# A change to a kernel

A Trainium2 kernel in raw Bass. Each change is traced through the code before it is run; then its result is given, and at the end why.

## The inputs

From the reference program:

~~~python
D_MODEL = 1024
BATCH = 1
SEQ = 256
DEPTH = 2
CHUNK = 64
N_A_LAYERS = DEPTH // 2
N_B_LAYERS = DEPTH - N_A_LAYERS
MIX_WIDTH = D_MODEL
MEM_TOKENS = 256
MEM_HEADS = 4
MEM_WIDTH = D_MODEL // 4
MEM_HEAD_DIM = MEM_WIDTH // MEM_HEADS
A_WIDTH = MIX_WIDTH - MEM_WIDTH
A_HEADS = 4
A_HEAD_DIM = A_WIDTH // A_HEADS
A_CONV = 4
B_HEAD_DIM = 64
B_HEADS = A_WIDTH // B_HEAD_DIM
B_WIDTH = B_HEADS * B_HEAD_DIM
BAND_CHUNKS = 9
BAND = BAND_CHUNKS * CHUNK
KV_PAD = BAND - CHUNK
MAX_REL = 128
REL_SIZE = MAX_REL + CHUNK
D_FF = ((8 * D_MODEL // 3 + 127) // 128) * 128
FFN_CONV = 3
A_IN = 4 * A_WIDTH + 2 * A_HEADS + MEM_WIDTH
B_IN = B_WIDTH + MEM_WIDTH
EPS = 1e-6
GRID_W = 64
CTX_LEN = 256
NA_HEADS = 8
NA_HEAD_DIM = 64
NA_WIDTH = NA_HEADS * NA_HEAD_DIM
NA_KH = 8
NA_KW = 16
HG_HEADS = 4
HG_KEY_DIM = 128
HG_VAL_DIM = 128
HG_KEY = HG_HEADS * HG_KEY_DIM
HG_VAL = HG_HEADS * HG_VAL_DIM
HG_CHUNK = 32
D_FF_2 = 2816
CONV_W = 3
N_EVEN = (DEPTH + 1) // 2
N_ODD = DEPTH // 2
def setup_inputs(seed=0):
    out = dict(first_inputs(seed))
    for name, value in second_inputs(seed + 1).items():
        if name != "x":
            out[name + "_2"] = value
    return out
def setup_inputs(seed=0):
    import zlib
    import numpy as np
    out = dict(_drawn_inputs(seed))
    spreads = {}
    factors = {'a_conv_b': 6.293,
     'ffn_conv_b': 3.687,
     'norm_mix_w_2': 4.556,
     'norm_ffn_w_2': 5.873,
     'na_rpb_2': 8.0,
     'hg_lb_logits_2': 8.0,
     'hg_norm_w_2': 8.0,
     'od_conv_b_2': 64.0,
     'ffn_conv_b_2': 8.0,
     'final_norm_w_2': 8.228}
    for name, (base, spread) in spreads.items():
        noise = np.random.default_rng([zlib.crc32(name.encode()), seed]).standard_normal(out[name].shape)
        drawn = base * np.exp(spread * noise) if base else spread * noise
        out[name] = __import__('jax').numpy.asarray(drawn.astype(out[name].dtype))
    for name, factor in factors.items():
        out[name] = (out[name] * factor).astype(out[name].dtype)
    return out
~~~

## The kernel

This version passes the check below. Parts that the changes do not touch are left out, as marked.

~~~python
import concourse.bass as bass
from concourse import mybir
from contextlib import ExitStack
FP = mybir.dt.float32
FR = mybir.dt.float32r
U32 = mybir.dt.uint32
ACT = mybir.ActivationFunctionType
ALU = mybir.AluOpType
AXX = mybir.AxisListType.X
P = 128
D = 1024
KB = D // P
T = 256
# ... lines 14 to 17 left out
NEG = -1e30
MH, MD = 4, 192
BH = 12
HGH = 4
# ... lines 22 to 28 stand in the diff
    for n, name in enumerate(order):
        if name == "ada":
            out.append((f"{prefix}{order[:n].count(name)}", 1, "ada", None))
# ... lines 32 to 38 stand in the diff
STREAM = [
    ("mk0", 1, "fm", "ctx"), ("mv0", 1, "tm", "ctx"),
    ("a_qm", 1, "fm", "lat"), *beside(A_BESIDE, None), ("a_qk", 4, "fm", "lat"), ("a_o", 3, "fm", "lat"),
    ("ada_a", 8, "ada", None), ("mk1", 1, "fm", "ctx"), ("mv1", 1, "tm", "ctx"), ("a_out", 4, "fm", "mix"), ("ffn0", 3 * NI, "ffn", "lat"),
    ("kv_k0", 1, "fm", "lat"), ("b_qm", 1, "fm", "lat2"), *beside(B_BESIDE, "ada_b"),
    ("b_out2", 2, "fm", "mix"), ("ffn1", 3 * NI, "ffn", "lat"),
    ("e_ff0", 1, "fm2", "both"), ("e_fb0", 1, "fm2", "both"), ("e_hq0", 1, "fm", "lat"), ("e_hi0", 1, "tm2", "both"),
    ("e_ff1", 1, "fm2", "both"), ("ada_h0", 3, "ada", None),
    ("e_hg0", 1, "fm", "lat"), ("e_hq1", 1, "fm", "lat"), ("ada_h1", 3, "ada", None),
    ("e_fb1", 1, "fm2", "both"), ("ada_h2", 3, "ada", None),
# ... lines 49 to 55 stand in the diff
class Job:
    def __init__(self, unit, kind, half, src, number, banked):
        self.unit, self.kind, self.half, self.src = unit, kind, half, src
        self.number, self.banked = number, banked
def plan():
    jobs, unit, number, banked, last, ada, seen, split = {}, 0, 0, 0, [], {}, 0, [0]
    for name, units, kind, src in STREAM:
        out = []
        if kind == "ada":
            ada[name] = seen
            seen += units
        for u in range(units):
            for half in range(2 if kind.endswith("2") else 1):
                fills = kind != "ada" and not (kind == "ffn" and ffn_kind(u) == "down")
                out.append(Job(unit + u, kind, half, src, number, banked if fills else None))
                number += kind != "ada"
                banked += fills
            last.append(number)
            split.append(split[-1] + (kind != "ada"))
        jobs[name] = out
        unit += units
    return jobs, unit, last, ada, split
# ... lines 78 to 81 left out
JOBS, NU, LAST, ADA, SPLIT = plan()
JOBS["b_out"] = JOBS["b_out0"] + JOBS["b_out1"] + JOBS["b_out2"]
B_BEGUN = {n: (6, 7, 0, 1, 2, 3, 4) for n in range(2)}
MODS = [(n, j) for n in ADA for j in JOBS[n]]
# ... lines 86 to 91 left out
H_ADA = ADA["ada_h0"]
def pieces_beside(order, prefix):
    out = {}
    for n, name in enumerate(order):
# ... lines 96 to 107 stand in the diff
               ("fin_w2", 8), ("a_conv", 60), ("a_head", 6), ("ffn_conv", 4 * NI * 8), ("od_conv", 32),
               ("ada_b", 96), ("hg_lb", 16), ("hg_w", 4), ("cc", 16), ("gate_b", 8)]:
    VECS[_n] = (_at, _w)
# ... lines 111 to 119 left out
def build(nc, io, out):
    JN = JOBS
    with ExitStack() as ctx:
# ... lines 123 to 210 left out
        hg = area(7168, HGH, T)
# ... lines 212 to 240 left out
        L = [psum("L0"), psum("L1")]
        Dn = [psum(f"D{i}") for i in range(4)]
        M0 = psum("M0")
        N0 = psum("N0")
        ident = cn("ident")
        m_rows = M0[:, T:512]
        ada_row = sb("ada_row", [P, T])
        m_cols = M0[:, 0:192].rearrange("p (a b) -> p a b", b=2)
        def tile(h, qb, q, k, w, v, mix, bufs, bias=None, needs=None):
            pr = (h % 2) * 64
            return dict(w=w, pr=pr, qb=qb, mix=mix + h // 2, bias=bias, v=v, p=bufs[0], needs=needs,
# ... lines 252 to 261 left out
        T_A = memory_tiles(0, qm, (a_p, a_t), "a_qm")
        T_B = memory_tiles(1, bqm, (b_p, b_t), "b_qm") + \
            [tile(h, qb, bq, lambda p, c, w: bk[p, c, 0:w], P * (qb + 1),
                  [bv[:, kb, h * 64:h * 64 + 64] for kb in range(qb + 1)], 0, (b_p, b_t),
                  band[:, h, P * qb:P * qb + P * (qb + 1)].unsqueeze(1), f"b_q{h // 4}")
             for h, qb in paired(BH)]
        T_N = [tile(h, qb, nq, lambda p, c, w: nk[c][p, 0:w], 512,
                    [nv[:, kb, h * 64:h * 64 + 64] for kb in range(4)], 0, (n_p, n_t),
# ... lines 270 to 276 stand in the diff
        unit_hi = sem("unit_hi")
        job_done, job_evac = sem("job_done"), sem("job_evac")
        out_done = sem("out_done")
        dve_step, act_step = sem("dve_step"), sem("act_step")
        R = {n: sem(n) for n in (
            "ones_set", "sc_clear", "cc_ready", "rows_clear", "ada_out", "ada_turned", "ctx_hi", "ctx_lo", "sq_done", "ss_done", "rv_done", "rs_done", "t_done",
            "h_hi_done", "h_lo_done", "rs_turn", "ctx_t", "sg_done", "v1_done", "rs1_done", "x_ready", "mod_ready", "q_silu", "o_sig",
# ... lines 284 to 289 left out
        MIX = {"memA": 2, "ml": 4, "memB": 6, "B": 12, "hg": 16, "na": 20, "od": 24}
# ... lines 291 to 305 left out
        def _(sp):
            for v in range(RING):
                sp.dma_start(raw[v][:], io["units"][v]).then_inc(raw_full[v], 16)
            whole = NU // RING
            with sp.Fori(1, whole) as g:
                for r in range(RING):
                    sp.wait_ge(raw_used[r], g)
                    sp.dma_start(raw[r][:], io["units"][bass.ds(RING * g + r, 1)].rearrange("a p n -> (a p) n")) \
                        .then_inc(raw_full[r], 16)
            for v in range(whole * RING, NU):
                sp.wait_ge(*used(v - RING))
                sp.dma_start(raw[v % RING][:], io["units"][v]).then_inc(raw_full[v % RING], 16)
# ... lines 318 to 322 left out
        def _(gp):
# ... lines 324 to 335 left out
            gp.wait_ge(R["at_o"], len(T_A) + 8)
# ... lines 337 to 339 left out
            gp.wait_ge(R["mix_lo_done"], MIX["hg"])
            gp.dma_start(nbias, io["nax"]).then_inc(ld["nbias"], 16)
        @block.scalar
        def _(act):
# ... lines 344 to 350 left out
            def rows_out():
                name, j = MODS[copied[0]]
                if copied[0] % 4 == 3:
# ... lines 354 to 356 left out
                    A.activation(ada_row[:], m_rows, ACT.Copy).then_inc(R["ada_out"], 1)
# ... lines 358 to 401 left out
            def attention(tl, t0, g0, banks, beside={}, after={}, extra={}):
                pairs = len(tl) // 2
                SB_, PT_, OB = banks
                for s in range(pairs + 3):
                    if s < pairs:
                        for i in (2 * s, 2 * s + 1):
                            a, g = tl[i], t0 + i
                            act.wait_ge(R["at_max"], g + 1)
                            if g >= 4:
                                act.wait_ge(R["at_tp"], g - 3)
                            A.activation(a["p"][g % 4][:, 0:a["w"]], SB_[g % len(SB_)][:, 0:a["w"]], ACT.Exp,
                                         bias=small[g % 4][:, 0:1], scale=1.0 if a["bias"] is None else -1.0,
                                         accum_out=small[g % 4][:, 1:2]) \
                                .then_inc(R["at_exp"], 1)
                    for i in (2 * s, 2 * s + 1):
                        kind, j = beside.get(i, (None, None))
                        if kind == "ada":
                            rows_out()
                        elif kind == "part":
                            upto(j[3])
                        elif kind == 0:
                            upto(j.unit + 2)
                        if i in extra:
                            extra[i]()
                        kind, j = beside.get(i - 2, (None, None))
                        if kind == 1 and j in after:
                            act.wait_ge(job_evac, j.banked + 1)
                            after[j]()
                    if 0 <= s - 2 < pairs and s % 2:
                        gg = (s - 2) // 2
                        act.wait_ge(R["at_o"], t0 + 4 * gg + 4)
                        A.activation(mix_hi[:, tl[4 * gg]["mix"], :], OB[(g0 + gg) % 2], ACT.Copy) \
                            .then_inc(R["mix_hi_done"], 1)
                    if 0 <= s - 1 < pairs:
                        a, g = tl[2 * s - 2], t0 + 2 * s - 2
                        w = a["w"]
                        if g >= 2:
                            act.wait_ge(R["at_o"], g)
                        if w <= T:
                            act.wait_ge(R["at_tp"], g + 2)
                            A.activation(a["t"][:, :, 0:w], Dn[2][:].rearrange("p (a b) -> p a b", b=T)[:, :, 0:w], ACT.Copy) \
                                .then_inc(R["at_pt"], 2)
                        else:
                            for c in range(2):
                                act.wait_ge(R["at_tp"], g + c + 1)
                                A.activation(a["t"][c], PT_[c], ACT.Copy).then_inc(R["at_pt"], 1)
# ... lines 448 to 491 left out
            A.activation(h_hi[:, :, T:512], t[:], ACT.Copy).then_inc(R["ctx_hi"], 1)
# ... lines 493 to 511 left out
            attention(T_A, 0, 0, NARROW, BESIDE_A, {JOBS[f"a_qk{n}"][0]: (lambda n=n: q_silu(n, None)) for n in range(2)})
# ... lines 513 to 525 left out
            for h in range(MH + 1):
# ... lines 527 to 534 left out
                if h:
# ... lines 536 to 539 left out
                    A.activation(m_sq[:, 0, :], Dn[2][:, 0:T], ACT.Square).then_inc(R["ml_sq"], 1)
                    A.activation(m_sq[pr:pr + 64, 1, :], Dn[2][pr:pr + 64, T:512], ACT.Square) \
# ... lines 542 to 579 left out
            A.activation(lb[:, 0:2], lb[:, 0:2], ACT.Exp).then_inc(R["lb_exp"], 1)
            def ctx_hi(k):
                act.wait_ge(R["mod_ready"], 1)
# ... lines 583 to 589 stand in the diff
                square(x, n)
                rows_hi(lambda k: vc("ffn_g", KB + k), n)
            jobs("b_out", b_rows)
# ... lines 593 to 613 left out
            for e in range(2 * HGH + 2):
# ... lines 615 to 618 left out
                if 0 < e <= 2 * HGH:
# ... lines 620 to 622 left out
                    A.activation(s_kt.rearrange("p a b -> p (a b)"), Dn[1][:], ACT.Copy).then_inc(R["hg_kdt"], 1)
# ... lines 624 to 636 left out
                if e == 2 * HGH:
                    upto(JOBS["e_nq"][0].unit + 1)
# ... lines 639 to 644 left out
                if e == 3:
                    of("e_hg0")
                    silu(hg[:, 0:2, :])
# ... lines 648 to 653 left out
                if e == 6:
                    of("e_hg1")
                    silu(hg[:, 2:4, :])
                if e >= 2 and e % 2 == 0:
                    h = e // 2 - 1
                    act.wait_ge(R["hg_o"], e)
                    A.activation(hf[1][:, h, 0:T], N0[:, 0:T], ACT.Copy).then_inc(R["hg_sq"], 1)
                    A.activation(hf[0][:, h, 0:T], N0[:, 0:T], ACT.Square).then_inc(R["hg_sq"], 1)
# ... lines 662 to 664 left out
                    A.activation(rs[:], var[:], ACT.Sqrt).then_inc(R["hg_rs"], 1)
                    act.wait_ge(R["hg_h"], h + 1)
                    A.activation(mix_hi[:, 4 + h, :], hf[0][:, h, T:512], ACT.Copy).then_inc(R["mix_hi_done"], 1)
# ... lines 668 to 674 stand in the diff
            apply(lambda k: mod[:, 0, 24 + k, 0:1])
            ffn("ffn2", 2, ACT.Gelu)
            stat(x, ffn_parts(2))
            act.wait_ge(R["mod_ready"], 3)
# ... lines 679 to 695 left out
        def _(dve):
# ... lines 697 to 712 left out
            def bank(j):
                return L[j.banked % 2]
# ... lines 715 to 723 left out
            def stat(dim=D):
                dve.wait_ge(R["ss_done"], stats[0] + 1)
                stats[0] += 1
                step(V.tensor_scalar(var[:], N0[:, 0:T], 1.0 / dim, EPS, ALU.mult, ALU.add))
# ... lines 728 to 773 left out
            def attention(tl, t0, g0, mixbase, banks, beside={}, evac=None, after={}):
                pairs = len(tl) // 2
                SB_, PT_, OB = banks
                for s in range(pairs + 2):
                    fillers = [(i, *beside.get(i, (None, None))) for i in (2 * s, 2 * s + 1)]
                    if s < pairs:
                        for i in (2 * s, 2 * s + 1):
                            a, g = tl[i], t0 + i
                            dve.wait_ge(R["at_sc"], g + 1)
                            b = SB_[g % len(SB_)][:, 0:a["w"]]
                            if a["bias"] is None:
                                V.tensor_reduce(small[g % 4][:, 0:1], b, AXX, ALU.max, negate=True) \
                                    .then_inc(R["at_max"], 1)
                            else:
                                b = b.rearrange("p (a b) -> p a b", b=a["bias"].shape[-1])
                                V.tensor_tensor_reduce(b, b, a["bias"], -1.0, 3e38, ALU.add, ALU.min,
                                                       small[g % 4][:, 0:1]).then_inc(R["at_max"], 1)
                        for i in (2 * s, 2 * s + 1):
                            a, g = tl[i], t0 + i
                            dve.wait_ge(R["at_exp"], g + 1)
                            step(V.reciprocal(small[g % 4][:, 2:3], small[g % 4][:, 1:2]))
                            sync()
                            p = a["p"][g % 4][:, 0:a["w"]]
                            V.tensor_scalar(p, p, small[g % 4][:, 2:3], None, ALU.mult).then_inc(R["at_nrm"], 1)
                    for i, kind, j in fillers:
                        if kind == "part":
                            upto(j[3])
                        elif kind == 0:
                            upto(j.unit + 2)
                    for i, kind, j in fillers:
                        if kind == 1:
                            dve.wait_ge(job_done, j.number + 1)
                            evac[j](bank(j)).then_inc(job_evac, 1)
                        if i in after:
                            after[i]()
                    if 0 <= s - 2 < pairs and s % 2:
                        gg = (s - 2) // 2
                        m = tl[4 * gg]["mix"]
                        dve.wait_ge(R["mix_hi_done"], mixbase + gg + 1)
                        V.tensor_tensor(mix_lo[:, m, :], OB[(g0 + gg) % 2], mix_hi[:, m, :].bitcast(FP),
                                        ALU.subtract).then_inc(R["mix_lo_done"], 1)
# ... lines 815 to 829 left out
            def ffn(name, f, offsets, gate=None, scaled=True, g=None):
# ... lines 831 to 893 left out
                for n in range(4):
# ... lines 895 to 898 left out
                    if gate is None:
                        dst = x[:, 2 * n:2 * n + 2, :]
                        part = f_y if n % 2 else f_g
                        step(V.tensor_tensor(part, pair(Dn[n][:]), over_rows(rs[:]), ALU.mult))
                        sync()
                        V.tensor_tensor(dst, dst, part, ALU.add).then_inc(R["x_ready"], 1)
# ... lines 905 to 921 left out
            dve.wait_ge(R["ctx_hi"], 1)
# ... lines 923 to 964 left out
            def gate_columns():
# ... lines 966 to 972 left out
                V.memset(m_rows, 0.0).then_inc(R["rows_clear"], 1)
# ... lines 974 to 977 left out
            attention(T_A, 0, 0, 0, NARROW, BESIDE_A, stores, {2: gate_bias})
# ... lines 979 to 987 left out
            def weight_logs(h):
                dve.wait_ge(R["ml_s"], h + 1)
                step(V.tensor_copy(m_em[h % 2], Dn[1][:, T:512]))
                step(V.tensor_scalar(m_arg[:, 0:T], Dn[1][:, 0:T], g_col[:, 0, h:h + 1], 0.0, ALU.add, ALU.min))
                V.tensor_scalar(m_arg[:, T:T + P], Dn[1][:, P:T], g_col[:, 1, h:h + 1], 0.0, ALU.add, ALU.min) \
                    .then_inc(R["ml_arg"], 1)
            def weigh(h):
                dve.wait_ge(R["ml_mask"], 2 * h + 2)
                V.scalar_tensor_tensor(m_p, Dn[0][:, 0:384], MD ** -0.5, m_e, ALU.mult, ALU.mult) \
                    .then_inc(R["ml_p"], 1)
            def numerator(h):
# ... lines 999 to 1003 left out
                step(V.scalar_tensor_tensor(m_d, Dn[3][:, 0:T], -1.0, m_em[h % 2], ALU.mult, ALU.max))
                sync()
                step(V.scalar_tensor_tensor(m_d, Dn[3][:, 0:T], 1.0, m_d, ALU.mult, ALU.max))
# ... lines 1007 to 1009 left out
                step(V.scalar_tensor_tensor(ao[:, full, :], Dn[2][:, 0:T], vc("a_head", full), ao[:, full, :],
                                            ALU.mult, ALU.mult))
                step(V.scalar_tensor_tensor(ao[hp, half, :], Dn[2][hp, T:512], vc("a_head", half)[hp],
                                            ao[hp, half, :], ALU.mult, ALU.mult))
            def variance(h):
                dve.wait_ge(R["ml_ss"], h + 1)
                sync()
                V.scalar_tensor_tensor(m_v[:, h, :], N0[:, 0:T], 1.0 / MD, m_d2, ALU.mult, ALU.add) \
# ... lines 1018 to 1042 left out
            for i in range(2):
                b3 = slice(3 * i, 3 * i + 3)
                dve.wait_ge(R["ml_h"], 4 * i + 4)
                dve.wait_ge(R["mix_hi_done"], MIX["memA"] + i + 1)
                V.tensor_tensor(mix_lo[:, b3, :], m_hm[:, b3, :], mix_hi[:, b3, :].bitcast(FP), ALU.subtract) \
                    .then_inc(R["mix_lo_done"], 1)
            def modulation(layer, c0, c1, ready, gains, fin=None):
                dve.wait_ge(R["ada_turned"], 6 * layer + c1 // 8)
                bias = vc("ada_b", 48 * layer + c0, c1 - c0).unsqueeze(2).to_broadcast([P, c1 - c0, 2])
                step(V.tensor_tensor(mod[:, layer, c0:c1, :], m_cols[:, 48 * layer + c0:48 * layer + c1, :], bias, ALU.add))
                sync()
                for slot, blk, c, name, at in gains:
                    step(V.scalar_tensor_tensor(gain[:, slot, :], mod[:, layer, blk:blk + KB, c], 1.0,
                                                vc(name, at, KB), ALU.add, ALU.mult))
                sync()
                if fin is not None:
                    step(V.tensor_tensor(gain[:, fin, :], gain[:, fin, :], vc("fin_g", 0, KB), ALU.mult))
                    sync()
                V.tensor_copy(mod_mark[:], ones[:, 0:1]).then_inc(R["mod_ready"], 1)
                dve.wait_ge(R["mod_ready"], ready)
            jobs("mk1", to_mkv(1, 0))
            stat()
            modulation(0, 0, 16, 1, [(0, 8, 1, "mix_w2", 0), (1, 8, 0, "mix_w2", 0)], fin=1)
# ... lines 1066 to 1086 left out
            step(V.tensor_copy(rs_col[:], Dn[2][:, 0:2]))
# ... lines 1088 to 1099 left out
            def ctx_rows(k):
                if k >= 2:
                    c = k - 2
                    dve.wait_ge(R["h_hi_done"], rounded[0] + c + 1)
                    V.scalar_tensor_tensor(h_lo[:, c, T:512], ctx_t[c % 2], mod[:, 0, c, 1:2],
                                           h_hi[:, c, T:512].bitcast(FP), ALU.add, ALU.subtract).then_inc(R["h_lo_done"], 1)
                    dve.wait_ge(R["h_lo_done"], rounded[0] + c + 1)
                if k < KB:
                    dve.wait_ge(ld["ctx"], 32)
                    dve.wait_ge(R["rs_done"], 2)
                    V.scalar_tensor_tensor(ctx_t[k % 2], ctxx[:, k, :], gain[:, 0, k:k + 1], rs2, ALU.mult, ALU.mult) \
# ... lines 1111 to 1117 stand in the diff
            residual("b_out", g=lambda k: vc("ffn_g", KB + k))
            ffn("ffn1", 1, CAUSAL3, scaled=False)
            dve.wait_ge(R["lb_exp"], 1)
            step(V.tensor_tensor(lb[:, 3], lb[:, 0], lb[:, 1], ALU.add))
            sync()
            step(V.reciprocal(lb[:, 3], lb[:, 3]))
            sync()
# ... lines 1125 to 1131 stand in the diff
            sync()
            step(V.scalar_tensor_tensor(var[:], N0[:, T:512], 1.0 / D, v1, ALU.mult, ALU.add))
            sync()
# ... lines 1135 to 1164 left out
            def mask(e):
# ... lines 1166 to 1168 left out
                V.copy_predicated(s_am[e % 2], chunk_mask[e % 2].bitcast(U32), Dn[0][:, 0:T]) \
                    .then_inc(R["hg_am"], 1)
            def decays(e):
                d = e % 2
                dve.wait_ge(R["hg_g"], e + 1)
                order = (lambda ap: ap[:, ::-1]) if d else (lambda ap: ap)
                V.tensor_tensor_scan(order(s_b[d]), order(resets[d]), order(s_b[d]), 0.0, ALU.mult, ALU.add) \
# ... lines 1176 to 1179 left out
                end = c3[:, :, 0:1] if d else c3[:, :, CH - 1:CH]
                cend = s_b[d][:, T:T + 1] if d else s_b[d][:, 511:512]
                step(V.tensor_tensor(s_bd[d][:, 0:T].rearrange("p (c n) -> p c n", n=CH),
                                     end.to_broadcast([P, NCH, CH]), c3, ALU.subtract))
                V.tensor_tensor(s_bd[d][:, T:512], cend.to_broadcast([P, T]), s_b[d][:, T:512], ALU.subtract) \
                    .then_inc(R["hg_bd"], 1)
            def states(e):
# ... lines 1187 to 1190 left out
                step(V.tensor_copy(s_st[:, chunks[0], :], Dn[1][:, 0:P]))
                sync()
                for a, b in zip(chunks[:-1], chunks[1:]):
                    ins = V.scalar_tensor_tensor(s_st[:, b, :], s_st[:, a, :], s_dec[e % 2][:, a:a + 1],
                                                 Dn[2 + a // 4][:, (a % 4) * P:(a % 4) * P + P], ALU.mult, ALU.add)
# ... lines 1196 to 1209 left out
            for n in range(2):
# ... lines 1211 to 1213 left out
                homes[JOBS[f"e_hg{n}"][0]] = hg[:, 2 * n:2 * n + 2, :]
# ... lines 1215 to 1226 left out
            for i in range(1, passes + 3):
                if i < passes:
                    forget(i)
                if i >= 4 and i % 2 == 0:
# ... lines 1231 to 1236 left out
                    V.tensor_tensor(hf[0][:, h, T:512], hf[1][:, h, 0:T], hg[:, h, :], ALU.mult) \
# ... lines 1238 to 1244 left out
                if i >= 4 and i % 2 == 0:
                    dve.wait_ge(R["mix_hi_done"], MIX["B"] + h + 1)
                    V.tensor_tensor(mix_lo[:, 4 + h, :], hf[0][:, h, T:512], mix_hi[:, 4 + h, :].bitcast(FP),
                                    ALU.subtract).then_inc(R["mix_lo_done"], 1)
                if i >= 3 and i % 2:
                    h = (i - 3) // 2
                    dve.wait_ge(R["hg_ss"], h + 1)
                    step(V.tensor_scalar(var[:], N0[:, T:512], 1.0 / P, EPS, ALU.mult, ALU.add))
# ... lines 1253 to 1259 left out
                    upto(H_BESIDE[i][-1].unit)
                if i == passes:
                    upto(JOBS["e_nq"][1].unit)
                if i % 2 == 0 and i < passes:
                    values(i // 2)
            upto(JOBS["e_nq"][0].unit + 1)
# ... lines 1266 to 1275 stand in the diff
            apply(lambda k: gain[:, 2, k:k + 1], shift=lambda k: mod[:, 0, 24 + k, 0:1])
            ffn("ffn2", 2, CENTRED3, lambda k: mod[:, 0, 40 + k, 0:1])
            stat()
# ... lines 1279 to 1284 left out
            def short_conv(n):
                dve.wait_ge(job_evac, JOBS["o_cu"][2 * n + 1].banked + 1)
                at = VECS["od_conv"][0] + 8 * n
                if n:
                    dve.wait_ge(R["mix_lo_done"], MIX["na"] + n)
# ... lines 1290 to 1293 left out
            def short_lo(n):
                dve.wait_ge(R["mix_hi_done"], MIX["na"] + n + 1)
                V.tensor_tensor(mix_lo[:, 2 * n:2 * n + 2, :], ocv, mix_hi[:, 2 * n:2 * n + 2, :].bitcast(FP),
                                ALU.subtract).then_inc(R["mix_lo_done"], 1)
            for n, j in enumerate(JOBS["o_cu"]):
# ... lines 1299 to 1304 left out
                elif n:
# ... lines 1306 to 1314 left out
        def _(pe):
# ... lines 1316 to 1321 left out
            def job(j, first=False, h_base=None, mixed=None, parts=(0, 1), order=range(KB), mid=None, begin=True, end=True):
                s = j.unit % RING
                w = [r[s][:].rearrange("p (k n) -> p k n", n=256) for r in (whi, wlo)]
                rows = (mix_hi, mix_lo) if j.src == "mix" else (h_hi, h_lo)
                c0, cw = {"lat": (0, T), "lat2": (T, T), "mix": (0, T), "ctx": (T, T), "both": (0, 512)}[j.src]
                if 0 in parts and begin:
                    pe.wait_ge(*used(j.unit))
                    if j.banked >= 2:
                        pe.wait_ge(job_evac, j.banked - 1)
                b = L[j.banked % 2]
                halves = (0,) if j.kind == "fm2" else parts
                def product(part, k, start, stop):
                    if j.kind in ("fm", "ffn"):
                        dst = b[:, part * T:part * T + T]
                        W = [q[:, k, part * P:part * P + P] for q in w]
                        H = [q[:, k, c0:c0 + cw] for q in rows]
                    elif j.kind == "fm2":
                        dst = b[:]
                        W = [q[:, k, j.half * P:j.half * P + P] for q in w]
                        H = [q[:, k, :] for q in rows]
                    else:
                        dst = b[:, part * 256:part * 256 + 256]
                        at = (c0 if j.kind == "tm" else j.half * T) + part * P
                        W = [q[:, k, at:at + P] for q in rows]
                        H = [q[:, k, :] for q in w]
                    return mm3(dst, W, H, start, stop)
                if first:
                    for n, k in enumerate(order):
                        if h_base is not None:
                            pe.wait_ge(R["h_lo_done"], h_base + k + 1)
                        if mixed is not None:
                            pe.wait_ge(R["mix_lo_done"], mixed(k))
                        for part in halves:
                            ins = product(part, k, begin and n == 0 and part == 0, end and n == len(order) - 1)
                        if mid and n == 5:
                            mid()
                else:
                    for part in halves:
                        for k in range(KB):
                            ins = product(part, k, k == 0, k == KB - 1)
                if 1 in parts and end:
                    ins.then_inc(job_done, 1)
            def jobs(name, fresh=False, after={}, mixed=None, order=range(KB), mid=None, begun={}):
                for n, j in enumerate(JOBS[name]):
                    rest = [k for k in order if k not in begun.get(n, ())]
                    job(j, n in begun or n == 0 and (fresh or mixed is not None), h_in[0] if fresh else None, mixed,
                        order=rest, mid=mid, begin=n not in begun)
# ... lines 1369 to 1372 left out
            def turn(n):
                pe.wait_ge(R["ada_out"], n + 1)
                for c in range(2):
                    ins = mm(m_cols[:, 8 * n + c:8 * n + 8:2, :], ada_row[:, c * P:c * P + P], cn("fold"), start=True, stop=True)
                ins.then_inc(R["ada_turned"], 1)
            def modulate(n, first=False):
                v, u = MODS[n][1].unit, n % 4
                if u == 0 and not first:
                    turn(n // 4 - 1)
                pe.wait_ge(raw_full[v % RING], 16 * (v // RING + 1))
                for i in range(2):
                    for g in range(4):
                        k = 2 * g + i
                        ins = mm(m_rows[32 * g:32 * g + 8, :], sc[:, k, 6 - 2 * u:14 - 2 * u],
                                 raw[v % RING][:, k * 256:k * 256 + 256], start=i == 0 and u == 0, stop=i == 1 and u == 3)
                ins.then_inc(raw_used[v % RING], 1)
            def sums(i):
                pe.wait_ge(R["sq_done"], 4 * stats[0] + i + 1)
                for k in (2 * i, 2 * i + 1):
                    ins = mm(N0[:, 0:T], ones[:, 0:P], sq[:, k, :], start=k == 0, stop=k == KB - 1)
# ... lines 1393 to 1401 left out
            def residual(name, mixed, order=range(KB), late=False, begun={}):
                if name == "e_out":
                    pe.wait_ge(R["mix_lo_done"], MIX["na"])
                jobs(name, after={1: lambda: sums(0), 2: lambda: sums(1)}, mixed=mixed, order=order, begun=begun)
                if not late:
                    last_sums()
            def attention(tl, t0, g0, mixbase, banks, beside={}, after={}, mixed=None):
                pairs = len(tl) // 2
                SB_, PT_, OB = banks
                for s in range(pairs + 2):
# ... lines 1412 to 1417 left out
                                pe.wait_ge(job_evac, stored(a["needs"]))
                            mm(SB_[g % len(SB_)][:, 0:a["w"]], a["q"], a["k"], start=True, stop=True) \
                                .then_inc(R["at_sc"], 1)
# ... lines 1421 to 1427 stand in the diff
                            job(j, parts=(kind,))
                        if i in after:
                            after[i]()
# ... lines 1431 to 1454 left out
            def boundary_sums(i):
                pe.wait_ge(R["sq_done"], 4 * stats[0] + i + 1)
                for k in (2 * i, 2 * i + 1):
                    mm(N0[:, 0:T], ones[:, 0:P], sq[:, k, :], start=k == 0, stop=k == KB - 1, skip_group_check=True)
                pe.wait_ge(R["sg_done"], 2 * i + 2)
                for k in (2 * i, 2 * i + 1):
                    ins = mm(N0[:, T:512], ones[:, 0:P], sg[:, k, :], start=False, stop=k == KB - 1, skip_group_check=True)
# ... lines 1462 to 1464 left out
            def ffn(name, f, mid=None, behind=sums):
                jl = JOBS[name]
                j0, u0, b0 = jl[0].number, jl[0].unit, jl[0].banked
                def chunk(r, i, which):
# ... lines 1469 to 1471 left out
                    b = L[(b0 + which) % 2]
                    w = [q[s][:].rearrange("p (k n) -> p k n", n=256) for q in (whi, wlo)]
                    for part in range(2):
                        for k in range(KB):
                            ins = mm3(b[:, part * T:part * T + T], [q[:, k, part * P:part * P + P] for q in w],
                                      [q[:, k, 0:T] for q in (h_hi, h_lo)], k == 0, k == KB - 1)
                    ins.then_inc(job_done, 1)
                def down(r, i, first=False):
# ... lines 1480 to 1483 left out
                    for kt in range(2):
                        for c in range(KB):
                            ins = mm3(Dn[c // 2][:, (c % 2) * T:(c % 2) * T + T],
# ... lines 1487 to 1490 left out
                def last_down():
# ... lines 1492 to 1495 left out
                    for c in range(KB):
                        for kt in range(2):
                            ins = mm3(Dn[c // 2][:, (c % 2) * T:(c % 2) * T + T],
# ... lines 1499 to 1505 left out
                job(jl[0], True, h_in[0], mid=mid)
                h_in[0] += KB
                for j in jl[1:4]:
                    job(j)
# ... lines 1510 to 1543 left out
            attention(T_A, 0, 0, 0, NARROW, BESIDE_A, {4: gate_transposes})
# ... lines 1545 to 1550 left out
            job(JOBS["a_o"][0])
            def scores(h):
# ... lines 1553 to 1555 left out
                mm(Dn[1][:, 0:T], sel, g_row[0:4, 4, :], start=True, stop=True)
                mm(Dn[1][:, T:512], sel, g_row[0:4, 5, :], start=True, stop=True)
                for sb_, (c, w) in enumerate(((0, T), (T, P))):
                    q0 = T - w
                    mm(Dn[0][:, c:c + w], ak[:, full, sb_ * P:sb_ * P + P], aq[:, full, q0:T],
                       start=True, stop=False)
                    ins = mm(Dn[0][:, c:c + w], ak[hp, half, sb_ * P:sb_ * P + P], aq[hp, half, q0:T],
# ... lines 1563 to 1571 left out
            pe.wait_ge(R["mix_lo_done"], MIX["memA"])
            scores(0)
            job(JOBS["a_o"][1])
            for h in range(MH):
# ... lines 1576 to 1582 left out
                weighted(Dn[2][:, 0:T], lambda s: av[:, s, full * P:full * P + P])
                weighted(Dn[2][hp, T:512], lambda s: av[:, s, half * P + pr:half * P + pr + 64])
                weighted(Dn[3][:, 0:T], lambda s: ones[:, 0:P]).then_inc(R["ml_num"], 1)
                if h < 2:
                    job(JOBS["a_o"][2], parts=(h,))
                pe.wait_ge(R["ml_sq"], 2 * h + 2)
                mm(N0[:, 0:T], ones[:, 0:P], m_sq[:, 0, :], start=True, stop=False)
                mm(N0[:, 0:T], ones[hp, 0:P], m_sq[hp, 1, :], start=False, stop=True).then_inc(R["ml_ss"], 1)
                modulate(2 * h, h == 0)
                modulate(2 * h + 1)
            turn(1)
# ... lines 1594 to 1597 left out
            residual("a_out", lambda k: MIX["memA"] + (k // 3 + 1 if k < 6 else 0), [6, 7, 0, 1, 2, 3, 4, 5], late=True)
# ... lines 1599 to 1602 left out
            for tb in range(2):
                ins = mm(Dn[2][:, tb:tb + 1], rs[0:1, tb * P:tb * P + P], ones[0:1, 0:1], start=True, stop=True)
            ins.then_inc(R["rs_turn"], 1)
# ... lines 1606 to 1618 stand in the diff
            jobs("e_hi0")
            def head_sums(h):
                pe.wait_ge(R["hg_sq"], 2 * h + 2)
                mm(N0[:, T:512], ones[:, 0:P], hf[0][:, h, 0:T], start=True, stop=True).then_inc(R["hg_ss"], 1)
            for e in range(2 * HGH):
                h, d = e // 2, e % 2
                pe.wait_ge(R["hg_kd"], e + 1)
                for tb in range(2):
                    mm(Dn[0][:, tb * P:tb * P + P], s_k[d][:, tb * P:tb * P + P], s_q[d][:, tb * P:tb * P + P],
                       start=True, stop=True)
                for b in range(4):
                    ins = nc.tensor.transpose(Dn[1][:, b * P:b * P + P], s_bd[d][:, b * P:b * P + P], ident)
                ins.then_inc(R["hg_att"], 1)
                modulate(H_ADA + 3 * e, e == 0)
                job(H_BESIDE[e][0])
# ... lines 1634 to 1640 left out
                for tb in range(2):
                    mm(Dn[1][:, 0:P], s_kt[:, 2 + tb, :], hv[:, 2 + tb, h * P:h * P + P], start=tb == 0,
                       stop=tb == 1)
                for tb in range(2):
                    ins = mm(Dn[2 + tb][:], s_kt[:, tb, :], s_vb[:, tb, :], start=True, stop=True)
                ins.then_inc(R["hg_u"], 1)
                modulate(H_ADA + 3 * e + 1)
                if len(H_BESIDE[e]) == 2:
                    job(H_BESIDE[e][1])
# ... lines 1650 to 1653 left out
                for tb in range(2):
                    mm(N0[:, tb * P:tb * P + P], hv[:, tb, h * P:h * P + P], s_am[d][:, tb * P:tb * P + P],
                       start=d == 0 and tb == 0, stop=False, skip_group_check=True)
                for c in range(NCH):
                    ins = mm(N0[:, c * CH:c * CH + CH], s_st[:, c, :], s_q[d][:, c * CH:c * CH + CH],
                             start=False, stop=d == 1 and c == NCH - 1, skip_group_check=True)
                ins.then_inc(R["hg_o"], 1)
                modulate(H_ADA + 3 * e + 2)
            job(JOBS["e_nq"][0])
# ... lines 1663 to 1672 stand in the diff
            jobs("o_cu")
            residual("o_out", lambda k: MIX["na"] + k // 2 + 1)
            ffn("ffn3", 3)
def kernel(**inputs):
    import numpy as np
    import concourse.bacc as bacc
    from concourse.bass_utils import run_bass_kernel_spmd as run
    a = {k: np.asarray(v) for k, v in inputs.items()}
    def rows(m):
        return np.ascontiguousarray(m.T.reshape(KB, P, -1).transpose(1, 0, 2))
    def cols(v):
        v = v.reshape(v.shape[:-1] + (-1, P))
        return np.moveaxis(v, -1, 0)
    def units(w):
        n = w.shape[1] // 256
        return w.reshape(KB, P, n, 256).transpose(2, 1, 0, 3).reshape(n, P, 2048)
    def ffn_units(first, second, down):
        g, u = units(first), units(second)
        d = down.reshape(NI, 2, P, D).transpose(0, 2, 1, 3).reshape(NI, P, 2048)
# ... lines 1692 to 1694 left out
        return np.stack(out + [d[NI - 1]])
    wa, e, o = a["a_w_in"][0], a["ev_w_in_2"][0], a["od_w_in_2"][0]
    ev = [units(e[:, 512 * i:512 * i + 512]) for i in range(8)]
    oc, ou = units(o[:, D:2 * D]), units(o[:, 2 * D:])
    mem_kv = [units(a["mem_w_kv"][l]) for l in range(2)]
# ... lines 1700 to 1711 stand in the diff
        units(wa[:, 3080:]), units(wa[:, 1536:2304]), units(wa[:, :1536]), units(wa[:, 2304:3072]), ada[0][:8], mem_kv[1],
        units(a["a_w_out"][0]),
# ... lines 1714 to 1722 stand in the diff
    ]
    def taps(w, b, order):
        return np.concatenate([cols(w[list(order)]).transpose(0, 2, 1), cols(b)[:, :, None]], axis=2)
# ... lines 1726 to 1728 left out
    parts = {
        "mix_g": cols(a["norm_mix_g"]), "ffn_g": cols(a["norm_ffn_g"]), "kv_g": cols(a["kv_norm_g"]),
        "fin_g": cols(a["final_g"]), "mix_w2": cols(a["norm_mix_w_2"]), "ffn_w2": cols(a["norm_ffn_w_2"]),
# ... lines 1732 to 1734 left out
        "ffn_conv": np.stack(ffn_taps, 1),
        "od_conv": taps(a["od_conv_w_2"][0], a["od_conv_b_2"][0], CENTRED),
        "ada_b": cols(a["ada_b_2"]), "hg_lb": cols(a["hg_lb_logits_2"]), "hg_w": cols(a["hg_norm_w_2"][0]),
        "cc": cols(np.stack([a["c_2"][0], a["c_ctx_2"]])).transpose(0, 2, 1),
        "gate_b": np.broadcast_to(a["a_gate_b"][0], (P, 8)),
    }
    vecs = np.concatenate([parts[n].reshape(P, -1) for n in VECS], axis=1)
    i = np.arange(P)
    q, k = i[:, None], i[None, :]
    same = (q // CH) == (k // CH)
    f32 = np.float32
    scan_f, scan_b = np.ones((P, 512), f32), np.ones((P, 512), f32)
# ... lines 1747 to 1751 left out
    start = np.clip(c - 8, 0, 48)[:, None]
    cc = np.arange(64)[None, :]
    consts = {
        "ident": np.eye(P, dtype=f32), "causal": (q <= k).astype(f32),
        "m_f": np.tile((same & (q <= k)).astype(f32), (1, 2)), "m_b": np.tile((same & (q >= k)).astype(f32), (1, 2)),
        "scan_f": scan_f, "scan_b": scan_b, "row4": (i[:, None] // CH == np.arange(4)[None]).astype(f32),
        "fold": (i[:, None] % 32 == np.arange(8)[None]).astype(f32),
    }
    cons = np.concatenate([consts[n] for n in CONS], axis=1)
    hcons = np.concatenate([consts[n] for n in HCONS], axis=1)
    relx = np.pad(a["b_rel_bias"][0][:, ::-1], ((0, 0), (127, 193)), mode="edge")
    band = np.concatenate([relx[:, P * (1 - b) + 127 - i[:, None] + np.arange(P * (b + 1))[None]] for b in range(2)],
                          axis=2).transpose(1, 0, 2)
    late = (np.arange(384) // 64 == 1) | (np.arange(384) // 64 == 5)
    band = np.where((i[:, None] < 64)[:, :, None] & late[None, None], f32(NEG), band)
    rpb = np.pad(a["na_rpb_2"][0][:, 4:11, :], ((0, 0), (0, 0), (48, 48)))
    row, col = (1 - i // 64)[:, None, None] + np.arange(6)[None, :, None], (63 - c[:, None, None]) + cc[None]
    inside = ((cc >= start) & (cc < start + 16))[:, None, None, :]
    nax = np.where(inside, rpb[:, row, col].transpose(1, 0, 2, 3), f32(NEG)).reshape(P, 48, 64)
    arrays = {
        "x": rows(a["x"][0]), "mem": rows(a["mem"][0]), "ctx": rows(a["ctx_2"][0]),
        "vecs": vecs, "cons": cons, "gate": wa[:, 3072:3080].reshape(KB, P, 8).transpose(1, 0, 2),
        "units": np.concatenate(stream), "hcons": hcons, "band": band, "nax": nax,
# ... lines 1775 to 1777 left out
    for n in arrays:
        arrays[n] = np.ascontiguousarray(arrays[n])
# ... lines 1780 to 1784 left out
    return got.transpose(2, 1, 0).reshape(1, T, D)
~~~

## The check

Each version is built for the chip and then run in the instruction-level simulator with its race detector on. The run must end, and the outputs must be finite and agree with the reference within bounds. A version can fail by a data race, a semaphore race, a deadlock, NaN or inf, wrong values, a read of memory that it has not written, or a refusal by the build. The simulator fills memory that was never written with NaN and refuses most reads of bytes that still belong to an earlier tile.

## Change 1, to the kernel above

~~~diff
--- before.py
+++ after.py
@@ -22,7 +22,8 @@
 CH = 32
 NCH = T // CH
 B_BESIDE = """kv_v0 kv_v0 b_q0 b_q0 ada kv_k1 kv_k1 ada kv_v1 kv_v1 ada b_q1 b_q1 ada kv_k2 kv_k2 ada kv_v2 kv_v2 ada
-              b_q2 b_q2 ada b_out0 ada ada b_out1 ada ada b_out0 ada ada ada ada ada""".split()
+              b_q2 b_q2 ada ada b_out0 b_out1 b_out0 - b_out1 - b_out0 b_out1""".split()
+OUT_PARTS = ((6, 7, 0), (1, 2), (3,))
 A_BESIDE = "a_v0 a_v0 a_v1 a_v1 a_v2 a_v2 a_qk0 a_qk0 a_qk1 a_qk1".split()
 def beside(order, prefix):
     out = []
@@ -32,7 +33,7 @@
         elif name in ("b_out0", "b_out1"):
             if name == "b_out0" and name not in order[:n]:
                 out += [("b_out0", 1, "fm", "mix"), ("b_out1", 1, "fm", "mix")]
-        elif name not in order[:n]:
+        elif name != "-" and name not in order[:n]:
             kind = "tm" if name[:-1] in ("kv_v", "a_v") else "fm"
             out.append((name, 1, kind, "lat2" if name.startswith("b_q") else "lat"))
     return out
@@ -49,7 +50,7 @@
     ("e_hi1", 1, "tm2", "both"), ("ada_h3", 3, "ada", None),
     ("e_hg1", 1, "fm", "lat"), ("e_nk0", 1, "fm2", "both"), ("ada_h4", 6, "ada", None),
     ("e_nk1", 1, "fm2", "both"), ("ada_h5", 6, "ada", None),
-    ("e_nq", 2, "fm", "lat"), ("e_nv", 2, "tm2", "both"),
+    ("e_nq", 2, "fm", "lat"), ("e_nv", 2, "tm2", "both"), *[(f"ada_n{n}", 1, "ada", None) for n in range(8)],
     ("e_out", 4, "fm", "mix"), ("ffn2", 3 * NI, "ffn", "lat"),
     ("o_b", 4, "fm", "lat"), ("o_cu", 8, "fm", "lat"), ("o_out", 4, "fm", "mix"), ("ffn3", 3 * NI, "ffn", "lat"),
 ]
@@ -96,12 +97,13 @@
         if name == "ada":
             out[n] = ("ada", f"{prefix}{order[:n].count(name)}")
         elif name in ("b_out0", "b_out1"):
-            j, again = JOBS[name][0], name in order[:n]
-            out[n] = ("part", (j, (1, 2) if again else (6, 7, 0), not again, j.unit + 2))
-        else:
+            j, again = JOBS[name][0], order[:n].count(name)
+            out[n] = ("part", (j, OUT_PARTS[again], not again, JOBS["b_out0"][0].unit + 2))
+        elif name != "-":
             out[n] = (order[:n].count(name), JOBS[name][0])
     return out
 BESIDE_A, BESIDE_B = pieces_beside(A_BESIDE, None), pieces_beside(B_BESIDE, "ada_b")
+BESIDE_N = {2 * n + 1: ("ada", f"ada_n{n}") for n in range(8)}
 VECS = {}
 _at = 0
 for _n, _w in [("mix_g", 16), ("ffn_g", 16), ("kv_g", 8), ("fin_g", 8), ("mix_w2", 16), ("ffn_w2", 16),
@@ -270,7 +272,7 @@
                     rpb_and_zeros(h * 6 + 2 - 2 * qb))
                for h, qb in paired(8)]
         NARROW = ([Dn[0], Dn[1]], [Dn[2][:, 0:T], Dn[2][:, T:512]], [N0[:, 0:T], Dn[3][:, 0:T]])
-        WIDE = ([Dn[0], Dn[1], L[0], L[1]], [Dn[2][:], Dn[3][:]], [N0[:, 0:T], m_rows])
+        WIDE = ([Dn[0], Dn[1], L[1]], [Dn[2][:], Dn[3][:]], [N0[:, 0:T], L[0][:, 0:T]])
         ld = {n: sem(f"ld_{n}") for n in ("x", "mem", "vec", "con", "gate", "ctx", "band", "nbias", "hcons")}
         raw_full = [sem(f"raw_full{i}") for i in range(RING)]
         raw_used = [sem(f"raw_used{i}") for i in range(RING)]
@@ -583,7 +585,7 @@
                 act.wait_ge(R["ctx_t"], k + 1)
                 A.activation(h_hi[:, k, T:512], ctx_t[k % 2], ACT.Identity, bias=mod[:, 0, k, 1:2]) \
                     .then_inc(R["h_hi_done"], 1)
-            attention(T_B, len(T_A), 2, NARROW, BESIDE_B, extra={25 + k: (lambda k=k: ctx_hi(k)) for k in range(KB)})
+            attention(T_B, len(T_A), 2, NARROW, BESIDE_B, extra={23 + k: (lambda k=k: ctx_hi(k)) for k in range(KB)})
             upto(JOBS["b_out"][2].unit)
             def b_rows(n, j):
                 upto(JOBS["b_out"][3].unit)
@@ -668,7 +670,7 @@
             rows_out()
             jobs("e_nq")
             jobs("e_nv")
-            attention(T_N, len(T_A) + len(T_B), 10, WIDE)
+            attention(T_N, len(T_A) + len(T_B), 10, WIDE, BESIDE_N)
             jobs("e_out", lambda n, j: square(x, n))
             root()
             act.wait_ge(R["mod_ready"], 2)
@@ -1111,7 +1113,7 @@
                         .then_inc(R["ctx_t"], 1)
                 if k == KB + 1:
                     rounded[0] += KB
-            between = {24 + k: (lambda k=k: ctx_rows(k)) for k in range(KB + 2)}
+            between = {22 + k: (lambda k=k: ctx_rows(k)) for k in range(KB + 2)}
             between[5] = lambda: dve.wait_ge(ld["band"], 16)
             attention(T_B, len(T_A), 2, MIX["ml"], NARROW, BESIDE_B, stores, between)
             upto(JOBS["b_out"][2].unit)
@@ -1125,7 +1127,6 @@
             step(V.tensor_tensor(lb[:, 2], lb[:, 0], lb[:, 3], ALU.mult))
             sync()
             step(V.tensor_scalar(lb[:, 3], lb[:, 2], -1.0, 1.0, ALU.mult, ALU.add))
-            modulation(0, 16, 48, 2, [(2, 32, 0, "ffn_w2", 0)])
             dve.wait_ge(R["ss_done"], stats[0] + 1)
             stats[0] += 1
             step(V.tensor_scalar(v1, N0[:, 0:T], EPS / D, EPS * EPS, ALU.mult, ALU.add))
@@ -1266,10 +1267,12 @@
             jobs("e_nq", lambda n, j, b: V.tensor_scalar(nq[:, 2 * n:2 * n + 2, :], pair(b[:]), 0.125, None, ALU.mult))
             jobs("e_nv", lambda n, j, b: V.tensor_copy(nv[:, 2 * (n % 2):2 * (n % 2) + 2, 256 * (n // 2):256 * (n // 2) + 256],
                                                        pair(b[:])))
+            dve.wait_ge(R["ada_out"], 10)
+            modulation(0, 16, 48, 2, [(2, 32, 0, "ffn_w2", 0)])
             step(V.memset(n_zero, 0.0))
             sync()
             dve.wait_ge(ld["nbias"], 16)
-            attention(T_N, len(T_A) + len(T_B), 10, MIX["hg"], WIDE)
+            attention(T_N, len(T_A) + len(T_B), 10, MIX["hg"], WIDE, BESIDE_N)
             modulation(1, 0, 48, 3, [(3, 8, 0, "mix_w2", KB), (4, 32, 0, "ffn_w2", KB)])
             residual("e_out", lambda k: mod[:, 0, 16 + k, 0:1])
             stat()
@@ -1421,7 +1424,7 @@
                     for i in (2 * s, 2 * s + 1):
                         kind, j = beside.get(i, (None, None))
                         if kind == "ada":
-                            modulate(ADA[j], j.endswith("_b0"))
+                            modulate(ADA[j], j == "ada_b0")
                         elif kind == "part":
                             job(j[0], True, None, mixed, order=j[1], begin=j[2], end=False)
                         elif kind is not None:
@@ -1606,13 +1609,12 @@
             def b_mixed(k):
                 return MIX["memB"] + k + 1 if k < 6 else MIX["ml"] + k - 5
             attention(T_B, len(T_A), 2, MIX["ml"], NARROW, BESIDE_B, mixed=b_mixed)
-            turn(5)
+            turn(3)
             h_in[0] += KB
-            job(JOBS["b_out0"][0], True, None, b_mixed, order=(3, 4), begin=False, end=False)
-            job(JOBS["b_out1"][0], True, None, b_mixed, order=(1, 2, 3, 4), begin=False, end=False)
+            job(JOBS["b_out0"][0], True, None, b_mixed, order=(4,), begin=False, end=False)
+            job(JOBS["b_out1"][0], True, None, b_mixed, order=(4,), begin=False, end=False)
             residual("b_out", b_mixed, [6, 7, 0, 1, 2, 3, 4, 5], late=True, begun=B_BEGUN)
             ffn("ffn1", 1, last_sums, behind=boundary_sums)
-            pe.wait_ge(R["mod_ready"], 2)
             jobs("e_ff0", fresh=True)
             jobs("e_fb0")
             jobs("e_hq0")
@@ -1663,10 +1665,11 @@
             head_sums(HGH - 1)
             job(JOBS["e_nq"][1])
             jobs("e_nv")
-            turn(11)
             pe.wait_ge(R["mix_lo_done"], MIX["hg"])
             pe.wait_ge(job_evac, evacuated("e_out"))
-            attention(T_N, len(T_A) + len(T_B), 10, MIX["hg"], WIDE)
+            pe.wait_ge(R["mod_ready"], 2)
+            attention(T_N, len(T_A) + len(T_B), 10, MIX["hg"], WIDE, BESIDE_N)
+            turn(11)
             residual("e_out", lambda k: MIX["hg"] + (k + 1 if k < 4 else 0), [4, 5, 6, 7, 0, 1, 2, 3])
             ffn("ffn2", 2)
             jobs("o_b", fresh=True)
@@ -1700,12 +1703,14 @@
     ada = [units(a["ada_w_2"][l]) for l in range(2)]
     kv, bw = units(a["w_kv"]), units(a["b_w_in"][0])
     side = [n if n != "ada" else f"ada{B_BESIDE[:i].count(n)}" for i, n in enumerate(B_BESIDE)]
-    by_name = {f"ada{n}": ada[0][8 + n] for n in range(16)}
+    by_name = {f"ada{n}": ada[0][8 + n] for n in range(8)}
+    by_name["-"] = None
+    ada_h = np.concatenate([ada[0][16:], ada[1][:16]])
     for n in range(3):
         by_name.update({f"kv_k{n}": kv[n], f"kv_v{n}": kv[3 + n], f"b_q{n}": bw[n]})
     bo = units(a["b_w_out"][0])
     by_name.update(b_out0=np.stack([bo[0], bo[1]]))
-    beside_b = [by_name[n].reshape(-1, P, 2048) for n in dict.fromkeys(side) if n != "b_out1"]
+    beside_b = [by_name[n].reshape(-1, P, 2048) for n in dict.fromkeys(side) if n not in ("b_out1", "-")]
     up, up2 = a["ffn_w_up"], a["ffn_w_up_2"]
     stream = [
         mem_kv[0],
@@ -1714,9 +1719,9 @@
         ffn_units(up[0][:, FF:], up[0][:, :FF], a["ffn_w_down"][0]),
         kv[:1], bw[3:4], *beside_b, bo[2:],
         ffn_units(up[1][:, FF:], up[1][:, :FF], a["ffn_w_down"][1]),
-        ev[4][:1], ev[5][:1], ev[3][:1], ev[6][:1], ev[4][1:], ada[1][:3], ev[7][:1], ev[3][1:], ada[1][3:6],
-        ev[5][1:], ada[1][6:9], ev[6][1:], ada[1][9:12], ev[7][1:], ev[1][:1], ada[1][12:18], ev[1][1:], ada[1][18:],
-        ev[0], ev[2], units(a["ev_w_out_2"][0]),
+        ev[4][:1], ev[5][:1], ev[3][:1], ev[6][:1], ev[4][1:], ada_h[:3], ev[7][:1], ev[3][1:], ada_h[3:6],
+        ev[5][1:], ada_h[6:9], ev[6][1:], ada_h[9:12], ev[7][1:], ev[1][:1], ada_h[12:18], ev[1][1:], ada_h[18:],
+        ev[0], ev[2], ada[1][16:], units(a["ev_w_out_2"][0]),
         ffn_units(up2[0][:, :FF], up2[0][:, FF:], a["ffn_w_down_2"][0]),
         units(o[:, :D]), np.stack([oc, ou], 1).reshape(8, P, 2048), units(a["od_w_out_2"][0]),
         ffn_units(up2[1][:, :FF], up2[1][:, FF:], a["ffn_w_down_2"][1]),
~~~

### Trace

Step 1, the hunks in order.
- B_BESIDE reordered: 8 `ada`, three visits each to `b_out0`/`b_out1`, two `-`; OUT_PARTS added.
- `beside` skips `-`.
- STREAM gains `ada_n0..7` before `e_out`.
- `pieces_beside` picks the part by visit; BESIDE_N puts modulates at tiles 1,3..15.
- WIDE: scores in Dn0, Dn1, L1; outputs in N0 and L0[:,0:T] instead of m_rows.
- ACT `ctx_hi` moves from 25+k to 23+k; DVE `ctx_rows` from 24+k to 22+k.
- ACT, DVE and PE attention on T_N take BESIDE_N.
- DVE `modulation(0,16,48,2)` moves from after ffn1 to after e_nv, behind `ada_out` 10.
- PE: `first` test, `turn(5)` to `turn(3)`, orders (4,), the `mod_ready` 2 wait moved, `turn(11)` after attention.
- Host: unit order.

Step 2, counting modulation units. The new string has ada at 4,7,10,13,16,19,22,23: eight. ada_a gives 0..7, ada_b 8..15, ada_h 3+3+3+3+6+6=24 gives 16..39, ada_n 40..47. Total 48, as before. H_ADA is 16. On the host, by_name has ada0..7 = `ada[0][8+n]`; `ada_h` is layer 0 16..23 plus layer 1 0..15, 24 units cut 3,3,3,3,6,6; `ada[1][16:]` is 8 units after `ev[2]`, the STREAM place. `-` is filtered before `reshape`. Names and weights agree.

Step 3, the turns. `turn(n//4-1)` runs at u==0 unless first. Sequence: turn(0) at 4, turn(1) explicit, ada_b0 (8) first, turn(2) at 12, turn(3) explicit, 16 first, turn(4) at 20 through turn(8) at 36, ada_n0 is 40 with `j == "ada_b0"` false so turn(9), turn(10) at 44, turn(11) explicit. Each once, twelve in all; DVE's layer 1 wait of 6+6=12 is met, and its layer 0 wait of 6 is met by turn(5) during H.

Step 4. Can DVE read m_cols while PE or ACT uses bank M0? The PSUM page makes any two engines on one bank and quadrant a collision. At the moved modulation DVE waits `ada_out` 10. ACT's count reaches 10 when copied is 39, the `rows_out()` before its `jobs("e_nq")`, if the unchanged H loop makes its 23 calls before it. That copy needs modulate(39), so turn(8) is also complete. PE then touches no M0 until `pe.wait_ge(R["mod_ready"], 2)`, which stands before attention and its modulate(40). ACT's next M0 read follows modulate(43). The bank is quiet.

Step 5. Does removing PE's `mod_ready` wait before e_ff0 expose modulate(16)? The only M0 reader there was the modulation that moved. Gain slot 2 and mod 16..47 are read after attention N in the printed code (`apply(gain 2)`, e_out residual with 16+k, ffn2 with 40+k). ACT's printed wait for 2 is after e_out. The removed block ended with its own waits, but its neighbours write lb and v1, and `sync()` still stands before var reads v1. Nothing is left unordered.

Step 6, WIDE scores. t0 is 8+32=40. Tiles 40,41,42,43 use index 1,2,0,1: Dn1, L1, Dn0, Dn1. All three engines use `g % len(SB_)`. Tile 43 reuses tile 40's bank, needing exp of the first tile of the previous pair. PE's reuse wait lies in omitted lines 1412-1417; the function already serves lists of two and four. Can three deadlock? NARROW with two needs the whole previous pair, a stricter demand, so three adds no cycle. First uses: L0 and L1 are free by `evacuated("e_out")`, Dn by mix_lo HG and the H chain.

Step 7, output bank L0. Group gg uses OB[(10+gg)%2]: N0, L0, N0, L0. The BESIDE_N entries call modulate only, no job, so nobody else writes L0. Afterwards e_out jobs take L banks; `if name == "e_out": pe.wait_ge(R["mix_lo_done"], MIX["na"])` requires 20, which is 16+4, so all four groups have been read by ACT and DVE. The shape [P,256] matches the former m_rows. L0 and L1 are separate banks, so scores and outputs do not clear each other's bits. The m_rows zeros outside the 8-row strips are also no longer overwritten.

Step 8, accumulation in M0 during attention N. `start` occurs at i==0,u==0; turn, which clears bits over the bank, precedes it. Between 40 and 43 no turn comes. turn(10), at tile 9 in s=4, needs `ada_out` 11 from ACT's tile 7 in s=3. ACT gets there with exp of pair 3 and the PT copy of pair 1, both fed by PE s<=3. ACT's raw_used wait at s=3 is met by PE's modulate in the same s, after scores. No cycle.

Step 9, split projections. Indices: b_out0 24, b_out1 25, b_out0 26, b_out1 28, b_out0 30, b_out1 31. Parts (6,7,0),(1,2),(3,), then (4,), and B_BEGUN leaves 5: every k once per job. DVE finishes group gg at s=3+2gg, and k needs gg=k+2, so k=2 at s=11, used at s=13; k=3 at s=13, used at s=15; its ACT copy needs PE outputs of pair 11. Only earlier PE work is needed. `begin` is true only on visit 0. The two jobs hold different L banks, and b_out1's `job_evac` wait covers b_q2, evacuated by DVE at 21. `upto(b_out0.unit+2)` splits both units at 24 before PE needs b_out1 at 25.

Step 10. Do the earlier context writes hit lat2 rows still read by b_q2? b_q2 is at 20,21 (s=10). ctx_hi(0) writes h_hi[:,0,T:512] at 23 (s=11), after ACT waited at_max of pair 11, which follows at_sc that PE issued after b_q2; matmuls complete in order. DVE's first h_lo write is at 24, later still. The handshake is kept: ctx_rows(k) at 22+k needs ctx_hi(k-2) at 21+k; both shifted by two. The ctx_t storage and the second ctx load are omitted lines; the load is waited for by `ld["ctx"]`, 32.

Step 11, rings. After e_nv come eight ada units, which `upto` skips, so a short look-ahead cannot wait on a slot held by an unconsumed one. SP's loads follow PE's modulates. Does anything in the T_N areas overlay `sc`, now live through attention? Its allocation is omitted; `ada_row` has its own `sb`.

Step 12, weighing. No printed line gives a fault. The remaining doubt is in unseen lines: the score-bank wait at length three, `sc`'s place, and ctx_t's place. The riskiest new access is DVE's read of m_cols beside later modulates in M0, closed by `dve.wait_ge(R["ada_out"], 10)` together with `pe.wait_ge(R["mod_ready"], 2)`. The forecast is a pass.

Verdict before the run: it passes the check (chance of passing: 80 in 100).

### Result

The version passed the check. It also gave the right result on a Trainium2 chip.

## Why change 1 passed

A near version failed with a data race:

~~~text
PsumBankConflict: PSUM bank conflict (core 0): DVE READ(M0) and the earlier Activation READ(M0) both use PSUM bank 6, partitions 0-31, and nothing orders them: the earlier instruction is Activation instruction #445 and engine DVE is only synchronized with Activation instructions through #444.
Prior Instruction I-1025 : ACT Activation wait:S[ada_turned]>=9 out=[dt.float32@ada_row_set:[[256, 128], [1, 256]]] in=[dt.float32@M0_set+256:[[512, 128], [1, 256]], 0, 1, 0] func=ActivationFunctionType.Copy  update:S[ada_out]++1
[cut]
~~~

From that version to this one:

~~~diff
--- before.py
+++ after.py
@@ -273,5 +273,5 @@
                for h, qb in paired(8)]
         NARROW = ([Dn[0], Dn[1]], [Dn[2][:, 0:T], Dn[2][:, T:512]], [N0[:, 0:T], Dn[3][:, 0:T]])
-        WIDE = ([Dn[0], Dn[1], L[0], L[1]], [Dn[2][:], Dn[3][:]], [N0[:, 0:T], N0[:, T:512]])
+        WIDE = ([Dn[0], Dn[1], L[1]], [Dn[2][:], Dn[3][:]], [N0[:, 0:T], L[0][:, 0:T]])
         ld = {n: sem(f"ld_{n}") for n in ("x", "mem", "vec", "con", "gate", "ctx", "band", "nbias", "hcons")}
         raw_full = [sem(f"raw_full{i}") for i in range(RING)]
@@ -1265,8 +1265,9 @@
                     values(i // 2)
             upto(JOBS["e_nq"][0].unit + 1)
-            modulation(0, 16, 48, 2, [(2, 32, 0, "ffn_w2", 0)])
             jobs("e_nq", lambda n, j, b: V.tensor_scalar(nq[:, 2 * n:2 * n + 2, :], pair(b[:]), 0.125, None, ALU.mult))
             jobs("e_nv", lambda n, j, b: V.tensor_copy(nv[:, 2 * (n % 2):2 * (n % 2) + 2, 256 * (n // 2):256 * (n // 2) + 256],
                                                        pair(b[:])))
+            dve.wait_ge(R["ada_out"], 10)
+            modulation(0, 16, 48, 2, [(2, 32, 0, "ffn_w2", 0)])
             step(V.memset(n_zero, 0.0))
             sync()
@@ -1667,4 +1668,5 @@
             pe.wait_ge(R["mix_lo_done"], MIX["hg"])
             pe.wait_ge(job_evac, evacuated("e_out"))
+            pe.wait_ge(R["mod_ready"], 2)
             attention(T_N, len(T_A) + len(T_B), 10, MIX["hg"], WIDE, BESIDE_N)
             turn(11)
~~~

The place most easily broken is the moved `modulation(0, 16, 48, 2, ...)`. DVE reads `m_cols` in bank M0, while ACT copies `m_rows` out of the same bank through `rows_out`. The PSUM page counts two engines in one bank and quadrant as a collision, reads against reads included, and the message applies the same rule.

In the near version this call stood before `jobs("e_nq", ...)` with no wait on ACT. Its own wait is `ada_turned` 6, which turn(5) meets during the H loop. The message names DVE READ(M0) against ACT #445, waiting for `ada_turned` 9. That fits the tenth row copy, since turns 0 to 8 make nine. DVE was ordered only through #444.

Here `dve.wait_ge(R["ada_out"], 10)` makes DVE wait for exactly that copy, made after unit 39. The copy also implies that PE has finished turn(8) and modulate(39).

On the other side, `pe.wait_ge(R["mod_ready"], 2)` holds turn(9) and modulate(40) until DVE has read. ACT's eleventh copy needs unit 43, so it comes later still. What happens without the PE wait alone was not run apart. The near version also kept both output halves in N0; its message does not concern that pair.

The trace in hindsight. The forecast was right. Step 4 decided it: it names the DVE read of `m_cols`, the tenth `ada_out` at unit 39, and the PE wait for `mod_ready` 2. Recounted and agreeing: 8+8+24+8 = 48 units, twelve turns, t0 = 40, banks 1, 2, 0, 1, `b_out` visits at 24 to 31, and 16+4 = 20 for `MIX["na"]`.

Steps 4 and 8 rested on left-out lines of `rows_out`, step 6 on the left-out score-bank wait, step 10 on the place of `ctx_t`, and step 11 on the look-ahead and the place of `sc`. The pass settles these doubts for the simulator, and the right result on the chip agrees.

To carry over. When a read of a PSUM bank is moved among another engine's reads and writes of that bank, count which semaphore value covers that engine's last earlier access, reads included, and check that the next access by another engine, reads included, comes behind a wait for the moved read.
